# A change to a kernel

A Trainium2 kernel in raw Bass. Each change is traced through the code before it is run; then its result is given, and at the end why.

## The inputs

From the reference program:

~~~python
D_MODEL = 2048
BATCH = 1
SEQ = 256
DEPTH = 1
POOL_WIDTH = D_MODEL // 2
POOL_WINDOWS = (2, 4, 8, 16)
POOL_GROUP = POOL_WIDTH // len(POOL_WINDOWS)
LRU_WIDTH = D_MODEL // 2
LRU_HEADS = 8
LRU_HEAD_DIM = LRU_WIDTH // LRU_HEADS
CONV_WIDTH = 4
LRU_C = 8.0
MIX_WIDTH = POOL_WIDTH + LRU_WIDTH
IN_PROJ_WIDTH = POOL_WIDTH + 2 * LRU_WIDTH
PEER_HEADS = 8
PEER_N_KEYS = 128
PEER_N_EXPERTS = PEER_N_KEYS * PEER_N_KEYS
PEER_D_KEY = 256
PEER_HALF = PEER_D_KEY // 2
PEER_TOPK = 16
PEER_CHUNK = 128
EPS = 1e-6
CHUNK = 64
Q_BLOCK = 128
SB_HEADS = 8
SB_HEAD_DIM = 128
D_SB = SB_HEADS * SB_HEAD_DIM
D_CONV = D_MODEL // 2
CONV_WIDTH_2 = 31
D_FF = 4 * D_MODEL
IN_SPLITS = (D_SB, D_SB, D_SB, D_CONV, D_CONV, D_MODEL, D_MODEL)
D_IN = sum(IN_SPLITS)
_drawn_inputs = setup_inputs
def setup_inputs(seed=0):
    out = dict(first_inputs(seed))
    for name, value in second_inputs(seed + 1).items():
        if name != "x":
            out[name + "_2"] = value
    return out
def setup_inputs(seed=0):
    import zlib
    import numpy as np
    out = dict(_drawn_inputs(seed))
    spreads = {}
    factors = {'pool_b': 3.428,
     'gate_a_b': 22.026,
     'gate_x_b': 21.4,
     'g_pre_mix_2': 3.081,
     'g_conv_ln_2': 46.533,
     'b_conv_ln_2': 44.447,
     'g_post_mix_2': 10.321,
     'g_pre_mlp_2': 32.573,
     'g_post_mlp_2': 62.31,
     'b_in_2': 4.02,
     'b_dw_2': 5.443}
    for name, (base, spread) in spreads.items():
        noise = np.random.default_rng([zlib.crc32(name.encode()), seed]).standard_normal(out[name].shape)
        drawn = base * np.exp(spread * noise) if base else spread * noise
        out[name] = __import__('jax').numpy.asarray(drawn.astype(out[name].dtype))
    for name, factor in factors.items():
        out[name] = (out[name] * factor).astype(out[name].dtype)
    return out
~~~

## The kernel

This version passes the check below. Parts that the changes do not touch are left out, as marked.

~~~python
from contextlib import ExitStack
import concourse.bass as bass
from concourse import mybir
from concourse.alu_op_type import AluOpType as ALU
F32 = mybir.dt.float32
F32R = mybir.dt.float32r
BF16 = mybir.dt.bfloat16
U32 = mybir.dt.uint32
ACT = mybir.ActivationFunctionType
AX = mybir.AxisListType
T = 256
NRAW = 8
# ... lines 13 to 15 left out
COLS = [("g1", 16), ("pool_b", 8), ("pool_scale", 8), ("conv_w", 32), ("conv_b", 8), ("gab", 8), ("gxb", 8),
        ("lam", 8), ("g2", 16), ("gf", 16), ("gpm", 16), ("b_in", 72), ("w_dw", 8 * TAPS), ("b_dw", 8),
# ... lines 18 to 25 left out
LX, PL, GT, OT, WQ = 0, 8, 16, 24, 40
KEPT = 8
UB = [56 + 16 * c for c in range(KEPT)] + [56 + 32 * c for c in range(KEPT, 8)]
VB = [56 + 16 * KEPT + 16 * c for c in range(KEPT)] + [b + 16 for b in UB[KEPT:]]
F0, SG, MG, YO = 312, 352, 384, 400
M0 = 416
UPB = [M0 + 32 * c for c in range(4)]
DNB = [M0 + 16 + 32 * c for c in range(4)]
GROUPS = {LX: 3, VB[0]: 2, M0: 3}
# ... lines 35 to 37 left out
def stage_of(u):
    if u < PL:
        return "lx", u, 0
    if u < GT:
        return "pl", u - PL, 0
    if u < OT:
        return "gt", u - GT, 0
    if u < WQ:
        return "ot", u - OT, 0
    if u < UB[0]:
        return "wq", u - WQ, 0
    if u < F0:
# ... lines 50 to 54 left out
    if u < SG:
        j, w = divmod(u - F0, 5)
        return ("gb", "ga", "qkv", "qkv", "qkv")[w], j, w - 2
    if u < MG:
        return "sg", (u - SG) // 2, (u - SG) % 2
    if u < YO:
        return "mg", u - MG, 0
    if u < M0:
        return "yo", u - YO, 0
    c, j = divmod(u - M0, 32)
# ... lines 65 to 67 left out
for _u in range(N):
    if _u in GROUPS:
        HALVES += [(_u + _n, _p) for _p in range(2) for _n in range(GROUPS[_u])]
    elif _u not in INSIDE:
# ... lines 72 to 74 left out
for _h, (_u, _p) in enumerate(HALVES):
    POS[_u][_p] = _h
BANK = [u + max(0, min(u, YO) - MG) for u in range(N + 1)]
SCALE_V = list(range(OT)) + list(range(UB[0], VB[0])) + list(range(F0, MG))
SCALED = []
_n = [0, 0]
for _u in range(N):
    _n[_u in SCALE_V] += STAGE[_u][0] in ("lx", "pl", "gt", "wq", "u", "gb", "ga", "qkv", "sg")
    SCALED.append(_n[_u in SCALE_V])
TSQ = []
_n = 0
for _u in range(N):
    TSQ.append(_n)
    _n += {"gt": 1, "ot": 1, "wq": 1, "u": 1, "gb": 1, "ga": 1, "qkv": 1, "sg": 1, "mg": 2, "up": 1}.get(STAGE[_u][0], 0)
    if _u == F0 - 1:
        NORM_TS = _n
        _n += 1
MIX = ((0, 1), (1, 2), (2, 4), (4, 6), (6, 8), (8, 10), (10, 12), (12, 14), (14, 16))
MIX_POOL = (4, 7)
MIX_DVE = [n for n in range(len(MIX)) if n not in MIX_POOL]
MIX_OF = [n for n, (a, b) in enumerate(MIX) for _ in range(a, b)]
def evacuated_at(u):
    held = {0: 4, 1: 4, 2: 4, 3: 5, WQ: WQ + 2, F0: F0 + 3, F0 + 1: F0 + 3, M0: M0 + 3, M0 + 1: M0 + 3, M0 + 2: M0 + 4}
    return [w for w in range(max(0, u - 3), min(u, N)) if held.get(w, w + 1) == u]
def split_ahead(u):
    return [h for h in ((6,) if u == 0 else (2 * u + 5, 2 * u + 6)) if h < NH]
NARROW = (M0 - 1, N - 1)
# ... lines 102 to 108 stand in the diff
BETA_AT = {13: (0,), 15: (1,), 17: (2,), 18: (3,)}
SCAN_AT = {16: (0,), 17: (1,), 18: (2, 3), 19: (4, 5), 20: (6, 7)}
GATES_AT = {5: (0, 1), 6: (2,), 7: (3, 4), 8: (5, 6), 9: (7,)}
SPLIT_X = {0: (0, 1), 1: (2,), 7: (3, 4, 5)}
TAIL_END = [7, 13, 18, 22]
ROUNDS = [(t, h) for h in range(8) for t in range(2)]
TOP_AT, CAND_AT = {}, {}
for _u in range(WQ + 4, WQ + 22):
    if _u >= WQ + 6 and _u % 2 == 0:
        CAND_AT[(_u - WQ - 6) // 2] = len(TOP_AT) + len(CAND_AT)
    if _u == WQ + 4:
        TOP_AT[0] = len(TOP_AT) + len(CAND_AT)
    if _u < WQ + 19:
        TOP_AT[_u - WQ - 3] = len(TOP_AT) + len(CAND_AT)
AT0 = [F0 + 10 * a + 11 for a in range(4)]
AT_PE, AT_ACT, AT_DVE, AT_POOL = (1, 7, 10), (2, 3, 9, 11), (2, 4, 8), (5, 8)
PAIRED = list(range(F0 + 1, F0 + 5)) + [a + t + 1 for a in AT0 for t in AT_PE] + [SG + 21, SG + 25]
PHASED += [F0 + 5] + [a + t + 2 for a in AT0 for t in (1, 7)] + [AT0[3] + 12, SG + 22, SG + 26]
def attention_at(u, slots):
    return [(a, n) for n, t in enumerate(slots) for a in range(4) if u == AT0[a] + t]
SUM_AT = {SG: (1, 2, 3, 4), SG + 10: (5,), SG + 15: (6,), SG + 19: (7,)}
def silu_at(u):
    n = 2 * (u - SG - 26)
    return (n, n + 1) if 0 <= n < 8 else ()
TAPS_FIVE = range(SG + 4, SG + 9)
DW_READY = {u: sum(w in range(F0 + 1, SG, 5) for v in range(F0, u + 1) for w in evacuated_at(v)) for u in range(F0, MG)}
def build(nc, ins, out):
    ctx = ExitStack()
    with ctx:
# ... lines 138 to 154 left out
        ZA = sb("ZA", [128, 16, 512], F32R)
        X = sb("X", [128, 16, T])
# ... lines 157 to 218 left out
        def C(name, i=0):
            return col[:, COL0[name] + i:COL0[name] + i + 1]
# ... lines 221 to 230 left out
        s_gc, s_out = sem("s_gc"), sem("s_out")
# ... lines 232 to 235 left out
        s_zih, s_zi, s_zoh, s_zo, s_zch, s_zc, s_zmh, s_zm, s_zrh, s_zr, s_zfh, s_zf = (
            sem(n) for n in ("s_zih", "s_zi", "s_zoh", "s_zo", "s_zch", "s_zc", "s_zmh", "s_zm", "s_zrh", "s_zr", "s_zfh", "s_zf"))
        s_mean, s_root, s_rcp, s_sqr, s_acc = (sem(n) for n in ("s_mean", "s_root", "s_rcp", "s_sqr", "s_acc"))
        s_fo, s_pad, s_gpp, s_sqx, s_fs = (
            sem(n) for n in ("s_fo", "s_pad", "s_gpp", "s_sqx", "s_fs"))
# ... lines 241 to 249 left out
        s_xg, s_nfp, s_nfd, s_rc, s_xs = (
            sem(n) for n in ("s_xg", "s_nfp", "s_nfd", "s_rc", "s_xs"))
# ... lines 252 to 259 left out
        def weights(u, p):
            st, i, c = STAGE[u]
            ks = range(8 * p, 8 * p + 8)
            if st == "lx":
                return ins["w_in"][8 + i, p], ZA, ks
            if st == "pl":
                return ins["w_in"][2 * POOL_G[i // 2] + i % 2, p], ZA, ks
            if st == "gt":
                return ins["w_in"][16 + i, p], ZA, ks
            if st == "ot":
                return ins["w_out"][i, p], ZB, ks if p else OUT_ORDER
            if st == "wq":
                return ins["wq"][i, p], ZA, ks
            if st == "u":
                return ins["pu"][16 * c + i, p], ZA, ks
            if st == "v":
                return ins["pv"][i, 2 * c + p], ZB, ks
            if st == "gb":
                return ins["w_in2"][32 + i, p], ZA, ks
            if st == "ga":
                return ins["w_in2"][24 + i, p], ZA, ks
            if st == "qkv":
                return ins["w_in2"][8 * c + i, p], ZA, ks
            if st == "sg":
                return ins["w_in2"][40 + 16 * c + i, p], ZA, ks
            if st == "mg":
                return ins["w_sc"][i, p], ZB, ks
            if st == "yo":
                return ins["w_o"][i, p], ZA, ks
            if st == "up":
                return ins["w_up"][16 * c + i, p], ZA, ks
            return ins["w_down"][i, 2 * c + p], ZB, ks
        def scaled(u):
            return (s_scv if u in SCALE_V else s_scl), SCALED[u]
        def low_of(b):
            return b + 1 - sum(BANK[w] < b for w in NARROW)
        def mixed(n):
            a, b = MIX[n]
            if n in MIX_POOL:
                return U2[:, a:b, :]
            return MB[(1, 2, 0)[MIX_DVE.index(n) % 3]][:, 0:256 * (b - a)].rearrange("p (k t) -> p k t", k=b - a)
        def done(u, p=1):
            return POS[u][p] + 1
        xcut = (0, 1, 5, 10, 16)
        def spilled(u):
            n = u - UB[2]
            return s_hs[n % 4], 16 * (n // 4 + 1)
        def sync_program(sp_):
            for h, (u, p) in enumerate(HALVES):
                if h == 3:
                    sp_.wait_ge(s_x[2], 16)
                if h >= NRAW:
# ... lines 312 to 320 stand in the diff
                sp_.dma_start(out[:, 2 * n:2 * n + 2, :], X[:, 2 * n:2 * n + 2, :]).then_inc(s_out, 16)
            sp_.wait_ge(s_out, 128)
        def tensor_program(pe):
            def operand_ready(u, k):
                st, i, c = STAGE[u]
                if u == LX:
                    pe.wait_ge(s_zx, k + 1)
                elif u == OT and k < 8:
                    pe.wait_ge(s_zp, OUT_ORDER.index(k) + 1)
                elif u == OT:
                    pe.wait_ge(s_zg, k - 7)
                elif u == WQ:
                    pe.wait_ge(s_zh, k + 1)
                elif u in VB[:KEPT] and k % 2 == 0:
                    pe.wait_ge(s_za, 8 * c + k // 2 + 1)
                elif u in VB[KEPT:]:
                    pe.wait_ge(s_zu, 16 * (c - KEPT) + k + 1)
                elif u == F0:
                    pe.wait_ge(s_zi, k + 1)
                elif u == MG and k < 8:
                    pe.wait_ge(s_zo, k + 1)
                elif u == MG:
                    pe.wait_ge(s_zc, k - 7)
                elif u == YO:
                    pe.wait_ge(s_zm, k + 1)
                elif u == M0:
                    pe.wait_ge(s_zr, MIX_OF[k] + 1)
                elif u in DNB:
# ... lines 349 to 374 left out
            def half(u, p):
# ... lines 376 to 380 left out
                ks = list(enumerate(weights(u, p)[2]))
# ... lines 382 to 393 left out
            def group(u):
                units = range(u, u + GROUPS[u])
                for w in units:
                    bank_free(BANK[w])
                for p in range(2):
                    for n, k in enumerate(range(8 * p, 8 * p + 8)):
                        operand_ready(u, k)
                        for w in units:
# ... lines 402 to 432 left out
            def scores(i):
                M, S = MB[(14 + i) % 4], tS[TSQ[WQ + i] % 4]
# ... lines 435 to 440 left out
                pe.wait_ge(*scaled(WQ + i))
# ... lines 442 to 485 left out
            def last_norm():
                pair = [GB[(BANK[N - 1] + n + 1) % 4][:, :] for n in range(len(OUT_E))]
                def add(n, src, first):
                    k = slice(2 * OUT_E[n], 2 * OUT_E[n] + 2)
# ... lines 490 to 493 left out
                add(0, X, True)
# ... lines 495 to 501 left out
                add(1, X, True)
# ... lines 503 to 505 left out
                add(2, X, True)
                for n in range(len(OUT_E)):
                    pe.wait_ge(s_fm, n + 1)
                    add(n, Y, False).then_inc(s_last, 1)
            for u in range(N + 1):
                if u == M0:
# ... lines 512 to 517 left out
                elif u not in INSIDE:
# ... lines 519 to 527 left out
                if u == WQ + 1:
                    pe.wait_ge(s_pd, 8)
                    total(1, acc[0], None, (s_acc, 15)).then_inc(s_mean, 1)
                if u == WQ + 3:
                    scores(0)
                if WQ + 3 <= u < WQ + 18:
                    scores(u - WQ - 2)
                if u == F0 + 2:
                    total(2, acc[0], None, (s_acc, 45)).then_inc(s_mean, 1)
                    total(3, acc[1], None, (s_acc, 45)).then_inc(s_mean, 1)
                for a, step in attention_at(u, AT_PE):
                    attention(a, step)
                if u == SG + 20:
                    total(2, R1, None, (s_lns, 7)).then_inc(s_mean, 1)
                if u == SG + 24:
                    total(3, acc[0], None, (s_lnt, 3)).then_inc(s_mean, 1)
                if u == M0 + 14:
                    total(2, acc[0], None, (s_rss, 4)).then_inc(s_mean, 1)
        def walk(u, evac, prep):
            units, halves = evacuated_at(u), split_ahead(u)
            if u == M0:
                halves = []
# ... lines 550 to 555 stand in the diff
                    evac(n, 3)
# ... lines 557 to 562 stand in the diff
                for n, w in enumerate(units[:-1]):
                    for part in (1, 2, 3):
                        evac(w, part)
                    if n == 0:
                        for h in halves[1:]:
                            prep(h)
                halves = []
            if units:
                evac(units[-1], 1)
            for h in halves[:1]:
                prep(h)
            if units:
                evac(units[-1], 2)
            for h in halves[1:]:
                prep(h)
            if units:
                evac(units[-1], 3)
        def scalar_program(act):
            def prep(h):
                r, w = h % NRAW, h % NW
                act.wait_ge(s_raw[r], 16 * (h // NRAW + 1))
                if h >= NW:
                    act.wait_ge(s_mm, h - NW + 1)
                act.activation(hi[w][:, :, :], raw[r][:, :].rearrange("p (k n) -> p k n", k=8), ACT.Copy).then_inc(s_hi, 1)
            def low(u, n=0):
# ... lines 588 to 591 left out
                act.activation(tA[b % 3][:, :], GB[b % 4][:, 256:512], ACT.Copy).then_inc(s_low, 1)
            def evac(u, part):
                st, i, c = STAGE[u]
                b = tS[TSQ[u] % 4]
                if part == 1:
                    if u == M0 - 1:
                        prep(2 * M0 + 5)
                    if u not in NARROW:
                        low(u)
                if st == "gt" and part == 2:
                    act.wait_ge(*scaled(u))
                    act.activation(b[:, :], b[:, :], ACT.Gelu_apprx_tanh).then_inc(s_gel, 1)
                if st == "gt" and part == 3:
                    if i == 4:
                        act.wait_ge(s_scan, 8)
                    act.wait_ge(s_gm, i + 1)
                    act.activation(ZB[:, 8 + i, 0:256], b[:, :], ACT.Copy).then_inc(s_zgh, 1)
                if st == "ot" and part == 1:
                    act.wait_ge(s_xa, i + 1)
# ... lines 611 to 617 stand in the diff
                        act.wait_ge(s_key, 16)
                    if i == 0 and c == 1:
                        act.wait_ge(s_idx, 2)
                    act.wait_ge(*scaled(u))
                    act.activation((A1 if c else Y)[:, i, :], b[:, :], ACT.Gelu_apprx_tanh).then_inc(s_ag, 1)
                if st == "u" and 2 <= c < KEPT and part == 2:
                    act.wait_ge(*scaled(u))
                    act.activation(b[:, :], b[:, :], ACT.Gelu_apprx_tanh).then_inc(s_ag, 1)
                if st == "u" and 2 <= c < KEPT and part == 3:
                    act.wait_ge(s_ag, 16 * c + i + 1)
                    act.dma_start(hscr[c - 2][:, T * i:T * i + T], b[:, :]).then_inc(spilled(u)[0], 16)
                if st == "u" and c >= KEPT and part == 2:
                    act.wait_ge(*scaled(u))
                    act.activation(b[:, :], b[:, :], ACT.Gelu_apprx_tanh).then_inc(s_gl2, 1)
                if st == "u" and c >= KEPT and part == 3:
                    act.wait_ge(s_gm2, 16 * (c - KEPT) + i + 1)
                    act.wait_ge(s_mm, done(VB[c - 1] + 15, i // 8))
                    act.activation(ZB[:, i, 0:256], b[:, :], ACT.Copy).then_inc(s_zuh, 1)
                if st == "v" and c == 7 and part == 2:
                    act.wait_ge(s_join, BANK[u] + 1)
                    if i >= 2:
# ... lines 639 to 649 stand in the diff
                        act.wait_ge(s_mean, 4)
                    else:
                        act.wait_ge(s_glu, i - 1)
                    act.wait_ge(*scaled(u))
                    act.activation(acc[i % 2][:, :], b[:, :], ACT.Sigmoid, bias=C("b_in", 32 + i)).then_inc(s_sgl, 1)
                if st == "qkv" and part == 3:
                    if i >= 4:
                        act.wait_ge(s_qk, 2 * ((i - 4) // 2) + 2)
                    act.wait_ge(*scaled(u))
                    act.activation(qkv[:, i % 4, c, :], b[:, :], ACT.Identity, bias=C("b_in", 8 * c + i)).then_inc(s_qkv, 1)
                if st == "sg" and part == 3:
                    if c and i == 10:
                        act.wait_ge(s_dw, 8 * TAPS)
                    act.wait_ge(*scaled(u))
                    act.activation((SGC if c else SGS)[:, i, :], b[:, :], ACT.Sigmoid,
                                   bias=C("b_in", 40 + 16 * c + i)).then_inc(s_sig, 1)
                if st == "mg" and part == 1:
                    low(u, 1)
                if st == "mg" and part == 3:
                    act.wait_ge(s_mg, 3 * i + 3)
                    act.activation(ZA[:, i, 0:256], b[:, :], ACT.Copy).then_inc(s_zmh, 1)
# ... lines 671 to 675 left out
                if st == "yo" and i < 15 and part == 2:
                    act.activation(U2[:, i, :], Y[:, i, :], ACT.Copy, scale=gpp[:, i:i + 1]).then_inc(s_u, 1)
                    for k in ((0, 1) if i == 0 else (i + 1,)):
                        act.wait_ge(s_xs, k + 1)
                        act.activation(U1[:, k, :], X[:, k, :], ACT.Copy, scale=C("gpmlp", k)).then_inc(s_u, 1)
                    if i < 14:
                        act.activation(Y[:, i, :], Y[:, i, :], ACT.Copy, scale=C("gpost", i)).then_inc(s_yg, 1)
                if u == M0 - 1 and part == 1:
# ... lines 684 to 687 left out
                    act.activation(U2[:, i, :], G, ACT.Copy, scale=gpp[:, i:i + 1]).then_inc(s_u, 1)
                    act.wait_ge(s_mean, 7)
                    act.wait_ge(s_lnx, 1)
                    for r in (MB[3][:, 0:256], R2[:, :]):
                        act.activation(r, MB[0][:, 0:256], ACT.Sqrt, scale=1.0 / 2048, bias=C("eps")).then_inc(s_root, 1)
                    post_mix()
                if u == M0 - 1 and part == 2:
                    act.wait_ge(s_join, BANK[u] + 1)
                    for k in (14, 15):
                        act.activation(Y[:, k, :], Y[:, k, :], ACT.Copy, scale=C("gpost", k)).then_inc(s_yg, 1)
                if st == "up" and part == 3:
# ... lines 699 to 701 left out
                    act.activation(ZB[:, i, 0:256], b[:, :], ACT.Copy).then_inc(s_zfh, 1)
                if st == "dn" and c == 3 and part == 2:
                    act.wait_ge(s_join, BANK[u] + 1)
                    if i >= 2:
                        act.wait_ge(s_acc, min(i, 15) + 59)
                    act.activation(tQ[i % 2][:, :], Y[:, i, :], ACT.Square).then_inc(s_sqr, 1)
                    act.activation(Y[:, i, :], Y[:, i, :], ACT.Copy, scale=C("gpostmlp", i)).then_inc(s_yd, 1)
                    if i == 15:
                        act.wait_ge(s_mean, 9)
                        act.activation(rtok, MB[3][:, 0:2], ACT.Sqrt, scale=1.0 / 2048, bias=C("eps")).then_inc(s_root, 1)
                        act.wait_ge(s_last, 2)
                        act.activation(R1[:, :], GB[BANK[u] % 4][:, 0:256], ACT.Copy).then_inc(s_fo, 1)
                        for n, p in enumerate(OUT_E):
# ... lines 715 to 720 stand in the diff
                        act.wait_ge(s_pmp, 2 * MIX_POOL.index(n) + 2)
                    else:
                        act.wait_ge(s_pmd, 2 * MIX_DVE.index(n) + 2)
                    act.activation(ZA[:, a:b, 0:256], mixed(n), ACT.Copy).then_inc(s_zrh, 1)
                    if n == 6:
                        prep(2 * M0 + 6)
            def gate_split(c, part):
                for n in range(4 * part, 4 * part + 4):
                    if c:
                        act.wait_ge(s_mm, done(VB[c] - 1, part))
                    act.wait_ge(s_gta, 4 * c + n // 2 + 1)
                    act.activation(ZB[:, 2 * n:2 * n + 2, 0:256], HB[c % 2][:, 2 * n:2 * n + 2, :], ACT.Copy).then_inc(s_zah, 1)
            def gates(j):
# ... lines 734 to 737 left out
                act.activation(rg[:, j, :], M[:, 0:256], ACT.Sigmoid, bias=C("gab", j)).then_inc(s_sg, 1)
                act.activation(ig[:, j, :], M[:, 256:512], ACT.Sigmoid, bias=C("gxb", j)).then_inc(s_sg, 1)
            def pool_split(n):
                for mi in range(2):
                    act.wait_ge(s_pd, 2 * n + mi + 1)
                    act.activation(ZB[:, 2 * POOL_G[n] + mi, 0:256], tQ[mi][:, :], ACT.Copy).then_inc(s_zph, 1)
            def decay(j0):
                for j in range(j0, j0 + 4):
                    act.wait_ge(s_sg, 2 * j + 2)
                    act.wait_ge(s_spd, 4)
                    act.activation(S1[:, j, :], rg[:, j, :], ACT.Tanh, scale=sp4[:, 2, j:j + 1]).then_inc(s_dec, 1)
                    act.activation(rg[:, j, :], rg[:, j, :], ACT.Exp, scale=sp4[:, 1, j:j + 1]).then_inc(s_dec, 1)
# ... lines 750 to 762 left out
            def attention(a, step):
                h0, Z, S = 2 * a, zs[a % 2], sp[a % 2]
                if step == 0:
                    for n in range(2):
                        act.wait_ge(s_qk, h0 + n + 1)
                        act.activation(Z[:, n, :], MB[1 + n][:, 0:384], ACT.Copy, scale=128 ** -0.5).then_inc(s_zt, 1)
                if step == 1:
# ... lines 770 to 774 left out
                    act.activation(S[:, :, :], S[:, :, :], ACT.Exp, scale=-1.0).then_inc(s_spx, 1)
# ... lines 776 to 780 left out
                if step == 3:
                    act.wait_ge(s_avm, a + 1)
                    act.activation(O[:, h0:h0 + 2, :].rearrange("p h t -> p (h t)"), MB[1][:, :], ACT.Copy).then_inc(s_av, 1)
            act.wait_ge(s_gpp, 1)
            act.activation(warm[:, :], warm[:, :], ACT.Copy)
            for i in range(4):
                act.dma_start(X[:, xcut[i]:xcut[i + 1], :], ins["xT"][:, xcut[i]:xcut[i + 1], :]).then_inc(s_x[i], 16)
# ... lines 788 to 792 left out
            for k in range(16):
                if k in xcut:
                    act.wait_ge(s_x[xcut.index(k)], 16)
                act.activation(ZA[:, k, 0:256], X[:, k, :], ACT.Copy, scale=C("g1", k)).then_inc(s_zxh, 1)
                for h in SPLIT_X.get(k, ()):
                    prep(h)
            def squares(i):
                act.activation(sqx[:, 4 * i:4 * i + 4, :], X[:, 4 * i:4 * i + 4, :], ACT.Square).then_inc(s_sqx, 1)
            squares(0)
            squares(1)
            for u in range(N + 1):
                if u in VB[1:KEPT]:
                    gate_split(VB.index(u), 0)
                if u in VB[:KEPT]:
                    gate_split(VB.index(u), 1)
                walk(u, evac, prep)
                if u == VB[0] - 1:
                    gate_split(0, 0)
                if u == F0:
                    act.wait_ge(s_mm, done(F0 - 1))
                    act.dma_start(mask[:, :], ins["con"][:, CEND:CEND + 384]).then_inc(s_mn, 16)
                    act.dma_start(neg[:, :], ins["con"][:, CEND + 384:CEND + 768]).then_inc(s_mn, 16)
                if WQ + 3 <= u < WQ + 19:
                    clear_g(u - WQ - 3)
# ... lines 817 to 823 left out
                if u == 3:
                    act.wait_ge(s_mean, 1)
                    act.activation(R1[:, :], MB[0][:, 0:256], ACT.Sqrt, scale=1.0 / 2048, bias=C("eps")).then_inc(s_root, 1)
# ... lines 827 to 830 left out
                if u == 5:
# ... lines 832 to 834 left out
                    act.activation(sp4[:, 0, :], sp4[:, 0, :], ACT.Exp, scale=-1.0).then_inc(s_spa, 1)
# ... lines 836 to 848 left out
                if u == WQ + 1:
                    act.wait_ge(s_mean, 2)
                    act.activation(R2[:, :], MB[1][:, 0:256], ACT.Sqrt, scale=1.0 / 2048, bias=C("eps")).then_inc(s_root, 1)
                if u == WQ + 2:
                    act.activation(io16[:, :].rearrange("p (a k) -> p a k", a=16), iota16.unsqueeze(2).broadcast_to([128, 16, 16]),
                                   ACT.Copy).then_inc(s_ifx, 1)
                if u in (60, 61, 63, 65):
                    n = (60, 61, 63, 65).index(u)
# ... lines 857 to 860 left out
                    act.activation(fxs[n % 2][:, :, :, :], If[:, t, :, half, :].unsqueeze(3).broadcast_to([128, 8, 16, 16]),
                                   ACT.Copy).then_inc(s_ifx, 1)
# ... lines 863 to 880 left out
                if u == F0 + 2:
                    act.wait_ge(s_mean, 3)
                    act.activation(R3[:, :], MB[2][:, 0:256], ACT.Sqrt, scale=1.0 / 2048, bias=C("eps")).then_inc(s_root, 1)
                    act.wait_ge(s_nfd, 1)
                    b = tS[NORM_TS % 4]
                    act.activation(b[:, :], b[:, :], ACT.Sqrt, scale=1.0 / 2048, bias=C("eps")).then_inc(s_root, 1)
                for a, step in attention_at(u, AT_ACT):
                    attention(a, step)
                if u in (SG + 12, SG + 13):
                    for j in range(4 * (u - SG - 12), 4 * (u - SG - 12) + 4):
                        act.wait_ge(s_av, 4)
                        act.activation(ZB[:, j, 0:256], O[:, j, :], ACT.Copy).then_inc(s_zoh, 1)
                if u == SG + 22:
# ... lines 894 to 896 left out
                if u == SG + 24:
                    act.wait_ge(s_mean, 6)
                    act.activation(R1[:, :], MB[3][:, 0:256], ACT.Sqrt, scale=1.0 / 1024, bias=C("eps")).then_inc(s_root, 1)
                for j in silu_at(u - 1):
                    act.wait_ge(s_sil, j + 1)
                    act.activation(ZB[:, 8 + j, 0:256], CV[:, j, :], ACT.Copy).then_inc(s_zch, 1)
                for j in silu_at(u):
                    act.wait_ge(s_lnx, 1)
                    act.activation(O[:, j, :], CV[:, j, :], ACT.Sigmoid, scale=C("gcl", j), bias=C("bcl", j)).then_inc(s_sgm, 1)
                    act.wait_ge(s_sgm, 2 * j + 1)
                    act.activation(CV[:, j, :], CV[:, j, :], ACT.Identity, scale=C("gcl", j), bias=C("bcl", j)).then_inc(s_sgm, 1)
                if u in (M0 - 3, M0 + 125):
                    act.wait_ge(s_gpp, 2)
                    act.activation(warm[:, :], gpp[:, 0:1], ACT.Sqrt, scale=0.0)
                if u == M0 + 10:
                    for n in range(4):
# ... lines 913 to 916 left out
                        act.activation(Y[:, 4 * n:4 * n + 4, :], X[:, 4 * n:4 * n + 4, :], ACT.Square).then_inc(s_rsq, 1)
        def vector_program(dve):
            def prep(h):
                r, w = h % NRAW, h % NW
                dve.wait_ge(s_hi, h + 1)
                dve.tensor_tensor(lo[r][:, :, :], raw[r][:, :].rearrange("p (k n) -> p k n", k=8),
                                  hi[w][:, :, :].bitcast(F32), ALU.subtract).then_inc(s_lo, 1)
# ... lines 924 to 927 left out
            def scale(u, b, R):
                dve.wait_ge(s_join, BANK[u] + 1)
                dve.tensor_tensor(b, b, R[:, :], ALU.mult).then_inc(s_scv, 1)
            def ring_free(q):
# ... lines 932 to 936 left out
                w = max(v for v in range(N) if TSQ[v] <= q - 4 and STAGE[v][0] not in ("lx", "pl", "v", "yo", "dn"))
                st, i, c = STAGE[w]
                if st == "ot":
                    dve.wait_ge(s_xa, i + 1)
                elif st == "wq":
                    dve.wait_ge(s_key, i + 1)
                elif st == "u" and c < 2:
                    dve.wait_ge(s_ag, 16 * c + i + 1)
                elif st == "u" and c < KEPT:
                    dve.wait_ge(*spilled(w))
                elif st == "gb":
                    dve.wait_ge(s_sgl, i + 1)
                elif st == "qkv":
                    dve.wait_ge(s_qkv, 3 * i + c + 1)
                elif st == "sg":
                    dve.wait_ge(s_sig, 2 * i + c + 1)
                elif st == "mg" and q - 4 > TSQ[w]:
                    dve.wait_ge(s_mg, 3 * i + 3)
            def evac(u, part):
# ... lines 956 to 961 left out
                    join(u, XL[i % 2][:, 3:259])
                if st == "lx" and part == 2:
                    x = XL[i % 2]
                    if i == 0:
                        dve.wait_ge(s_rcp, 1)
                    scale(u, x[:, 3:259], R1)
                    dve.wait_ge(*scaled(u))
                    dve.tensor_scalar(XC[:, i, :], x[:, 0:256], C("conv_w", i), C("conv_b", i), ALU.mult,
                                      ALU.add).then_inc(s_cv, 1)
                    for k in range(1, 4):
                        dve.wait_ge(s_cv, 4 * i + k)
                        dve.scalar_tensor_tensor(out=XC[:, i, :], in0=x[:, k:k + 256], scalar=C("conv_w", 8 * k + i),
                                                 in1=XC[:, i, :], op0=ALU.mult, op1=ALU.add).then_inc(s_cv, 1)
# ... lines 975 to 981 stand in the diff
                    join(u, b[:, :])
                if st == "gt" and part == 1:
                    scale(u, b[:, :], R1)
                if st == "gt" and part == 2:
# ... lines 986 to 992 stand in the diff
                if st == "gt" and part == 3:
# ... lines 994 to 1000 stand in the diff
                if st == "u" and c >= KEPT and part == 3:
                    dve.wait_ge(s_zuh, 16 * (c - KEPT) + i + 1)
                    dve.tensor_tensor(ZB[:, i, 256:512], b[:, :], ZB[:, i, 0:256].bitcast(F32),
                                      ALU.subtract).then_inc(s_zu, 1)
# ... lines 1005 to 1011 stand in the diff
                if st == "ga" and part == 2:
                    dve.wait_ge(*scaled(u))
                    dve.wait_ge(s_sgl, i + 1)
                    if i == 0:
                        dve.wait_ge(s_ucp, 5)
                    dve.scalar_tensor_tensor(out=UC[i % 5][:, 30:286], in0=b[:, :], scalar=C("b_in", 24 + i),
                                             in1=acc[i % 2][:, :], op0=ALU.add, op1=ALU.mult).then_inc(s_glu, 1)
                if st == "mg" and part == 1:
                    ring_free(q + 1)
                    join(u, tS[(q + 1) % 4][:, :], 1)
                if st == "mg" and part == 3:
                    dve.wait_ge(s_zmh, i + 1)
                    dve.tensor_tensor(ZA[:, i, 256:512], b[:, :], ZA[:, i, 0:256].bitcast(F32),
                                      ALU.subtract).then_inc(s_zm, 1)
                if u == M0 - 1 and part == 1:
                    prep(2 * M0 + 5)
                if st == "yo" and i < 15 and part == 1:
                    join(u, Y[:, i, :])
                if u == M0 - 1 and part == 1:
# ... lines 1031 to 1042 left out
                if st == "dn" and u < N - 1 and part == 1:
                    if c:
                        dve.wait_ge(s_dy, 16 * (c - 1) + i + 1)
                    elif i == 0:
# ... lines 1047 to 1054 left out
            def post_mix():
                def lows(n):
                    a, b = MIX[n]
                    dve.wait_ge(s_zrh, n + 1)
                    dve.tensor_tensor(ZA[:, a:b, 256:512], mixed(n), ZA[:, a:b, 0:256].bitcast(F32),
                                      ALU.subtract).then_inc(s_zr, 1)
                dve.wait_ge(s_root, 6)
                for n, (a, b) in enumerate(MIX):
                    if n not in MIX_POOL:
                        m = MIX_DVE.index(n)
# ... lines 1065 to 1073 left out
                    if n == 6:
                        prep(2 * M0 + 6)
                lows(8)
                dve.wait_ge(s_u, 32)
                dve.tensor_copy(Y[:, 15, :], GB[BANK[M0 - 1] % 4][:, 0:256]).then_inc(s_join, 1)
# ... lines 1079 to 1101 left out
            def pool_dense(n):
                M = MB[(n + 1) % 4]
                dve.wait_ge(s_pmm, n + 1)
                for mi in range(2):
                    k = 2 * POOL_G[n] + mi
                    dve.tensor_scalar(tQ[mi][:, :], M[:, 256 * mi:256 * mi + 256], C("pool_b", k), C("pool_scale", k),
# ... lines 1108 to 1113 left out
            def top16(srcs, vals, idxs, width, sem_, at, last):
                R = [mr[t][:, 0:width] for t in range(2)]
# ... lines 1116 to 1181 left out
            def gathered(n):
                t, half = divmod(n, 2)
                e = eqs[n % 2]
                for m, w in enumerate((8, 4, 2)):
# ... lines 1186 to 1192 left out
            def token_column():
# ... lines 1194 to 1196 left out
                dve.tensor_reduce(tcol[:, 0:1], IXF[:, 0, :], AX.X, ALU.add).then_inc(s_ixa, 1)
# ... lines 1198 to 1209 left out
            def softmax(t, step):
# ... lines 1211 to 1214 left out
                else:
                    dve.wait_ge(s_sfe, t + 1)
                    dve.tensor_reduce(sm[:, t, 0:8], g3, AX.X, ALU.add).then_inc(s_sfn, 1)
# ... lines 1218 to 1228 left out
            def depthwise(first, count):
                for x in range(first, min(first + count, 8 * TAPS)):
                    j, k = divmod(x, TAPS)
                    b, w = UC[j % 5], C("w_dw", 8 * k + j)
                    if k == 0:
                        dve.wait_ge(s_glu, j + 1)
                        dve.tensor_scalar(CV[:, j, :], b[:, 0:256], w, C("b_dw", j), ALU.mult, ALU.add).then_inc(s_dw, 1)
                    else:
                        dve.wait_ge(s_dw, x)
                        dve.scalar_tensor_tensor(out=CV[:, j, :], in0=b[:, k:k + 256], scalar=w, in1=CV[:, j, :],
                                                 op0=ALU.mult, op1=ALU.add).then_inc(s_dw, 1)
# ... lines 1240 to 1254 left out
            dve.memset(warm[:, :], 0.0).then_inc(s_gpp, 1)
            for k in range(16):
                dve.wait_ge(s_zxh, k + 1)
                dve.scalar_tensor_tensor(out=ZA[:, k, 256:512], in0=X[:, k, :], scalar=C("g1", k),
                                         in1=ZA[:, k, 0:256].bitcast(F32), op0=ALU.mult, op1=ALU.subtract).then_inc(s_zx, 1)
                for h in SPLIT_X.get(k, ()):
                    prep(h)
            def squares_sum(p):
                dve.wait_ge(s_sqx, 2 * p + 2)
                for n, w in enumerate((4, 2, 1)):
                    a, b = sqx[:, 8 * p:8 * p + w, :], sqx[:, 8 * p + w:8 * p + 2 * w, :]
                    if n:
                        dve.wait_ge(s_fs, 3 * p + n)
# ... lines 1268 to 1273 stand in the diff
                    gate_split(VB.index(u), 1)
                walk(u, evac, prep)
                if u == VB[0] - 1:
                    gate_split(0, 0)
                if u in (0, 1):
                    squares_sum(u)
                if u == 2:
                    dve.wait_ge(s_con, 32)
                    dve.tensor_tensor(gpp[:, :], col[:, COL0["gpost"]:COL0["gpost"] + 16],
                                      col[:, COL0["gpmlp"]:COL0["gpmlp"] + 16], ALU.mult).then_inc(s_gpp, 1)
                if u == 61:
                    decode()
                if u == 3:
# ... lines 1287 to 1315 left out
                if u == WQ + 2:
                    token_column()
                if u == WQ + 1:
                    dve.wait_ge(s_root, 2)
                    dve.reciprocal(R2[:, :], R2[:, :]).then_inc(s_rcp, 1)
                if WQ + 6 <= u < WQ + 22 and u % 2 == 0:
                    cand((u - WQ - 6) // 2)
                if u == WQ + 4:
                    route(0)
                if WQ + 4 <= u < WQ + 19:
                    route(u - WQ - 3)
# ... lines 1327 to 1330 left out
                    softmax(1, 0)
                if u in (63, 66):
                    softmax((u - 63) // 3, 1)
                if u == F0 + 2:
                    b = tS[NORM_TS % 4]
                    dve.wait_ge(s_root, 3)
                    dve.reciprocal(R3[:, :], R3[:, :]).then_inc(s_rcp, 1)
                    dve.wait_ge(s_mean, 4)
                    dve.wait_ge(s_nfp, 1)
                    dve.tensor_tensor(b[:, :], MB[3][:, 0:256], b[:, :], ALU.mult).then_inc(s_nfd, 1)
                    dve.wait_ge(s_root, 4)
                    dve.reciprocal(b[:, :], b[:, :]).then_inc(s_rcp, 1)
                if F0 + 2 <= u < SG + 18:
# ... lines 1344 to 1351 stand in the diff
                if u in (SG + 12, SG + 13):
                    for j in range(4 * (u - SG - 12), 4 * (u - SG - 12) + 4):
                        dve.wait_ge(s_zoh, j + 1)
                        dve.tensor_tensor(ZB[:, j, 256:512], O[:, j, :], ZB[:, j, 0:256].bitcast(F32),
                                          ALU.subtract).then_inc(s_zo, 1)
                if u == SG + 20:
                    dve.wait_ge(s_mean, 5)
                    dve.tensor_scalar(R1[:, :], MB[2][:, 0:256], 1.0 / 1024, None, ALU.mult).then_inc(s_lnu, 1)
                if u == SG + 21:
                    dve.wait_ge(s_lnu, 1)
                    dve.tensor_tensor(CV[:, :, :], CV[:, :, :], over(R1, 8), ALU.subtract).then_inc(s_lnc, 1)
                if u == SG + 23:
                    dve.wait_ge(s_lnq, 1)
# ... lines 1365 to 1370 left out
                if u == SG + 24:
                    dve.wait_ge(s_root, 5)
                    dve.reciprocal(R1[:, :], R1[:, :]).then_inc(s_rcp, 1)
                if u == SG + 25:
# ... lines 1375 to 1380 left out
                if MG <= u < YO:
                    dve.tensor_tensor(X[:, u - MG, :], X[:, u - MG, :], R3[:, :], ALU.mult).then_inc(s_xs, 1)
                if u == M0 + 2:
                    dve.reciprocal(R1[:, :], R2[:, :]).then_inc(s_rcp, 1)
                if M0 + 5 <= u < M0 + 9:
                    n = u - M0 - 5
                    k = slice(4 * n, 4 * n + 4)
                    dve.wait_ge(s_rcp, 6)
                    dve.wait_ge(s_yg, 4 * n + 4)
                    dve.tensor_tensor(Y[:, k, :], Y[:, k, :], over(R1, 4), ALU.mult).then_inc(s_rsd, 1)
                    if n == 3:
                        dve.wait_ge(s_rsd, 4)
                        dve.tensor_tensor(X[:, k, :], X[:, k, :], Y[:, k, :], ALU.add).then_inc(s_rsd, 1)
                if u == M0 + 11:
                    dve.wait_ge(s_rsq, 4)
                    dve.tensor_tensor(Y[:, 0:8, :], Y[:, 0:8, :], Y[:, 8:16, :], ALU.add).then_inc(s_rss, 1)
                if u == M0 + 12:
                    dve.wait_ge(s_rss, 1)
                    dve.tensor_tensor(Y[:, 0:4, :], Y[:, 0:4, :], Y[:, 4:8, :], ALU.add).then_inc(s_rss, 1)
                    dve.wait_ge(s_rss, 2)
# ... lines 1401 to 1407 stand in the diff
                    dve.wait_ge(s_rn, 2)
                    dve.tensor_tensor(R3[:, :], R3[:, :], R2[:, :], ALU.mult).then_inc(s_rn, 1)
                    dve.wait_ge(s_rn, 3)
                    dve.scalar_tensor_tensor(out=R3[:, :], in0=R3[:, :], scalar=C("eps16"), in1=R3[:, :], op0=ALU.mult,
                                             op1=ALU.mult).then_inc(s_rn, 1)
            dve.wait_ge(s_yd, 16)
            dve.wait_ge(s_last, 1)
            root = over(MB[2][:, 0:256], 2)
            for n in OUT_E:
                k = slice(2 * n, 2 * n + 2)
                dve.tensor_tensor(Y[:, k, :], Y[:, k, :], root, ALU.mult).then_inc(s_fm, 1)
            for m, n in enumerate(OUT_D):
                k = slice(2 * n, 2 * n + 2)
                P = MB[(0, 1, 3)[m]][:, :].rearrange("p (k t) -> p k t", k=2)
                dve.tensor_tensor(P, Y[:, k, :], root, ALU.mult).then_inc(s_fm, 1)
            for m, n in enumerate(OUT_D):
                k = slice(2 * n, 2 * n + 2)
                P = MB[(0, 1, 3)[m]][:, :].rearrange("p (k t) -> p k t", k=2)
                dve.wait_ge(s_fm, len(OUT_E) + m + 1)
                dve.tensor_tensor(X[:, k, :], X[:, k, :], P, ALU.add).then_inc(s_fd, 1)
        def pool_program(pool):
            def scale(u, b, R):
                pool.wait_ge(s_join, BANK[u] + 1)
                pool.tensor_tensor(b, b, R[:, :], ALU.mult).then_inc(s_scl, 1)
            def evac(u, part):
# ... lines 1433 to 1435 left out
                if st == "ot" and part == 1:
                    pool.wait_ge(s_join, BANK[u] + 1)
                    pool.tensor_tensor(X[:, i, :], b[:, :], X[:, i, :], ALU.add).then_inc(s_xa, 1)
# ... lines 1439 to 1443 left out
                if st in ("wq", "u") and u not in SCALE_V and part == 1:
                    if u == WQ:
                        pool.wait_ge(s_rcp, 2)
                    scale(u, b[:, :], R2)
# ... lines 1448 to 1452 left out
                if st == "v" and part == 1:
                    t = tA[BANK[u] % 3]
                    pool.wait_ge(s_low, low_of(BANK[u]))
                    pool.tensor_tensor(t[:, :], t[:, :], X[:, i, :], ALU.add).then_inc(s_vx, 1)
# ... lines 1457 to 1478 left out
                if u == M0 - 1 and part == 1:
                    pool.wait_ge(s_root, 7)
                    for n in MIX_POOL:
                        a, e = MIX[n]
                        pool.tensor_tensor(U1[:, a:e, :], U1[:, a:e, :], over(R2, e - a), ALU.mult).then_inc(s_pmp, 1)
                        pool.wait_ge(s_pmp, 2 * MIX_POOL.index(n) + 1)
# ... lines 1485 to 1520 left out
            for u in range(N + 1):
                walk(u, evac, lambda h: None)
                if u == F0:
# ... lines 1524 to 1526 left out
                if WQ + 5 <= u < WQ + 21 and u % 2 == 1:
                    h = (u - WQ - 5) // 2
# ... lines 1529 to 1541 left out
                if u == WQ + 1:
# ... lines 1543 to 1551 left out
                if u == F0 + 2:
# ... lines 1553 to 1578 left out
                if M0 + 5 <= u < M0 + 8:
                    n = u - M0 - 5
                    k = slice(4 * n, 4 * n + 4)
                    pool.wait_ge(s_rsd, n + 1)
                    pool.tensor_tensor(X[:, k, :], X[:, k, :], Y[:, k, :], ALU.add).then_inc(s_rsp, 1)
            pool.wait_ge(s_yd, 16)
            pool.wait_ge(s_fo, 1)
            for m, n in enumerate(OUT_P):
# ... lines 1587 to 1589 left out
                pool.tensor_tensor(X[:, k, :], X[:, k, :], Y[:, k, :], ALU.add).then_inc(s_fp, 1)
# ... lines 1591 to 1609 left out
def _constants(np):
# ... lines 1611 to 1617 left out
    for g, w in enumerate((2, 4, 8, 16)):
        c[:, CRC + 16 * g:CRC + 16 * g + 16] = 1.0 / np.minimum(np.arange(1, 17), w).astype(f)
    before = (i[:, None] < i[None, :]).astype(f)
# ... lines 1621 to 1624 left out
def kernel(**inputs):
# ... lines 1626 to 1631 left out
    named = {"g1": v["norm1_g"], "pool_b": v["pool_b"], "pool_scale": v["pool_scale"], "conv_w": v["conv_w"],
             "conv_b": v["conv_b"], "gab": v["gate_a_b"], "gxb": v["gate_x_b"], "lam": v["lru_lambda"],
             "g2": v["norm2_g"], "gf": v["norm_f_g"], "gpm": v["g_pre_mix_2"], "b_in": v["b_in_2"],
# ... lines 1635 to 1668 left out
~~~

## The check

Each version is built for the chip and then run in the instruction-level simulator with its race detector on. The run must end, and the outputs must be finite and agree with the reference within bounds. A version can fail by a data race, a semaphore race, a deadlock, NaN or inf, wrong values, a read of memory that it has not written, or a refusal by the build. The simulator fills memory that was never written with NaN and refuses most reads of bytes that still belong to an earlier tile.

## Change 1, to the kernel above

~~~diff
--- before.py
+++ after.py
@@ -102,7 +102,7 @@
 PHASED = [19, OT + 1, VB[0] + 2] + UB[KEPT:] + [v + 1 for v in VB[1:]] + [MG, YO + 1, M0 + 3, M0 + 5, M0 + 17, M0 + 19] + [
     u for c in range(1, 4) for u in (UPB[c], DNB[c] + 1)]
 OUT_E, OUT_D, OUT_P = (0, 1, 2), (3, 4, 5), (6, 7)
-OUT_PAIRS = (0, 1, 6, 2, 3, 4, 5, 7)
+OUT_PAIRS = (6, 3, 4, 5, 7)
 ROUTE_AT = {61: ((0, 0),), 62: ((1, 0), (2, 0), (3, 0)), 63: ((0, 1), (1, 1)), 64: ((2, 1), (3, 1), (0, 2)),
             65: ((1, 2), (2, 2), (3, 2)), 66: ((0, 3),), 67: ((1, 3), (2, 3), (3, 3))}
 INPUT_AT = {9: (0, 1, 2), 11: (3,)}
@@ -312,9 +312,7 @@
                     sp_.wait_ge(s_mm, h - NRAW + 1)
                 sp_.dma_start(raw[h % NRAW][:, :], weights(u, p)[0]).then_inc(s_raw[h % NRAW], 16)
             for n in OUT_PAIRS:
-                if n in OUT_E:
-                    sp_.wait_ge(s_fo, OUT_E.index(n) + 2)
-                elif n in OUT_P:
+                if n in OUT_P:
                     sp_.wait_ge(s_fp, 2 * OUT_P.index(n) + 2)
                 else:
                     sp_.wait_ge(s_fd, OUT_D.index(n) + 1)
@@ -550,6 +548,9 @@
             if u == 3:
                 evac(0, 1)
                 evac(1, 1)
+            if u == F0 + 2:
+                evac(F0, 1)
+                evac(F0 + 1, 1)
             if u == 4:
                 for n in (0, 1):
                     evac(n, 2)
@@ -557,6 +558,13 @@
                     if n == 0:
                         prep(halves[0])
                 units, halves = [2], halves[1:]
+            if u == F0 + 3:
+                for n in (F0, F0 + 1):
+                    evac(n, 2)
+                    evac(n, 3)
+                    if n == F0:
+                        prep(halves[0])
+                units, halves = [F0 + 2], halves[1:]
             if len(units) > 1:
                 for h in halves[:1]:
                     prep(h)
@@ -611,7 +619,7 @@
                     if i >= 3:
                         act.wait_ge(s_acc, i - 2)
                     act.activation((tQ[(i - 1) % 2] if i else acc[0])[:, :], X[:, i, :], ACT.Square).then_inc(s_sqr, 1)
-                if st == "ot" and part == 3:
+                if st == "ot" and part == (1 if i == 15 else 3):
                     act.activation(ZA[:, i, 0:256], X[:, i, :], ACT.Copy, scale=C("g2", i)).then_inc(s_zhh, 1)
                 if st == "u" and c < 2 and part == 3:
                     if i == 0 and c == 0:
@@ -639,11 +647,14 @@
                         act.wait_ge(s_acc, 2 * i + 12)
                     act.activation((tQ[0] if i else acc[0])[:, :], X[:, i, :], ACT.Square).then_inc(s_sqr, 1)
                     act.activation(X[:, i, :], X[:, i, :], ACT.Copy, scale=C("gf", i)).then_inc(s_xg, 1)
+                    if i == 15:
+                        act.wait_ge(s_xg, i + 1)
+                        act.activation(ZA[:, i, 0:256], X[:, i, :], ACT.Copy, scale=C("gpm", i)).then_inc(s_zih, 1)
                     if i >= 2:
                         act.wait_ge(s_acc, 2 * i + 13)
                     act.wait_ge(s_xg, i + 1)
                     act.activation((tQ[1] if i else acc[1])[:, :], X[:, i, :], ACT.Square).then_inc(s_sqr, 1)
-                if st == "v" and c == 7 and part == 3:
+                if st == "v" and c == 7 and i < 15 and part == 3:
                     act.activation(ZA[:, i, 0:256], X[:, i, :], ACT.Copy, scale=C("gpm", i)).then_inc(s_zih, 1)
                 if st == "gb" and part == 3:
                     if i < 2:
@@ -715,6 +726,9 @@
                             act.wait_ge(s_last, n + 3)
                             act.activation(X[:, 2 * p:2 * p + 2, :].rearrange("p k t -> p (k t)"),
                                            GB[(BANK[N - 1] + n + 1) % 4][:, :], ACT.Copy).then_inc(s_fo, 1)
+                        for n, p in enumerate(OUT_E):
+                            act.wait_ge(s_fo, n + 2)
+                            act.dma_start(out[:, 2 * p:2 * p + 2, :], X[:, 2 * p:2 * p + 2, :]).then_inc(s_out, 16)
             def post_mix():
                 for n, (a, b) in enumerate(MIX):
                     if n in MIX_POOL:
@@ -975,7 +989,7 @@
                 if st == "pl" and part == 1:
                     join(u, UP[(i // 2) % 2][:, i % 2, 16:272])
                     scale(u, UP[(i // 2) % 2][:, i % 2, 16:272], R1)
-                if st == "pl" and part == 2 and i % 2 == 1:
+                if st == "pl" and part == (1 if i == 1 else 2) and i % 2 == 1:
                     pool_tail(i // 2, u)
                 if st in ("gt", "ot", "wq", "u", "gb", "ga", "qkv", "sg", "mg", "up") and part == 1:
                     ring_free(q)
@@ -986,7 +1000,7 @@
                     dve.wait_ge(s_gel, i + 1)
                     dve.wait_ge(s_scan, i + 1)
                     dve.tensor_tensor(b[:, :], b[:, :], XC[:, i, :], ALU.mult).then_inc(s_gm, 1)
-                if u in SCALE_V and u >= WQ and part == 1:
+                if u in SCALE_V and u >= WQ and part == (2 if u in (F0, F0 + 1) else 1):
                     if u == F0:
                         dve.wait_ge(s_rc, 1)
                     scale(u, b[:, :], R2)
@@ -994,7 +1008,7 @@
                     dve.wait_ge(s_zgh, i + 1)
                     dve.tensor_tensor(ZB[:, 8 + i, 256:512], b[:, :], ZB[:, 8 + i, 0:256].bitcast(F32),
                                       ALU.subtract).then_inc(s_zg, 1)
-                if st == "ot" and part == 3:
+                if st == "ot" and part == (1 if i == 15 else 3):
                     dve.wait_ge(s_zhh, i + 1)
                     dve.scalar_tensor_tensor(out=ZA[:, i, 256:512], in0=X[:, i, :], scalar=C("g2", i),
                                              in1=ZA[:, i, 0:256].bitcast(F32), op0=ALU.mult, op1=ALU.subtract).then_inc(s_zh, 1)
@@ -1005,7 +1019,7 @@
                 if st == "v" and part == 1:
                     dve.wait_ge(s_vx, 16 * c + i + 1)
                     join(u, X[:, i, :])
-                if st == "v" and c == 7 and part == 3:
+                if st == "v" and c == 7 and part == (1 if i == 15 else 3):
                     dve.wait_ge(s_zih, i + 1)
                     dve.scalar_tensor_tensor(out=ZA[:, i, 256:512], in0=X[:, i, :], scalar=C("gpm", i),
                                              in1=ZA[:, i, 0:256].bitcast(F32), op0=ALU.mult, op1=ALU.subtract).then_inc(s_zi, 1)
@@ -1268,6 +1282,8 @@
                     dve.tensor_tensor(a if w > 1 else tQ[p][:, :].unsqueeze(1), a, b, ALU.add).then_inc(s_fs, 1)
             taps = 0
             for u in range(N + 1):
+                if u == SG + 19:
+                    depthwise(taps, 1000)
                 if u in VB[1:KEPT]:
                     gate_split(VB.index(u), 0)
                 if u in VB[:KEPT]:
@@ -1344,8 +1360,8 @@
                     n = min(4 if AT0[0] <= u < SG + 12 and u not in TAPS_FIVE else 5, TAPS * DW_READY[u] - taps)
                     depthwise(taps, n)
                     taps += n
-                if u in (SG + 18, SG + 19):
-                    depthwise(taps, 5 if u == SG + 18 else 1000)
+                if u == SG + 18:
+                    depthwise(taps, 5)
                     taps += 5
                 for a, step in attention_at(u, AT_DVE):
                     attention(a, step)
@@ -1401,7 +1417,7 @@
                     dve.tensor_tensor(Y[:, 0:2, :], Y[:, 0:2, :], Y[:, 2:4, :], ALU.add).then_inc(s_rss, 1)
                     dve.wait_ge(s_rss, 3)
                     dve.tensor_tensor(acc[0][:, :], Y[:, 0, :], Y[:, 1, :], ALU.add).then_inc(s_rss, 1)
-                if u == M0 + 15:
+                if u == M0 + 18:
                     dve.wait_ge(s_mean, 8)
                     dve.tensor_scalar(R3[:, :], MB[2][:, 0:256], 1.0 / 2048, C("eps"), ALU.mult, ALU.add).then_inc(s_rn, 1)
                     dve.tensor_tensor(R2[:, :], R2[:, :], R2[:, :], ALU.mult).then_inc(s_rn, 1)
~~~

### Trace

1. The hunks in order.
 a. `OUT_PAIRS` loses 0, 1, 2, so SyncE no longer stores them.
 b. SyncE drops the `s_fo` waits.
 c. `walk` at `F0 + 2` runs part 1 of units F0 and F0+1.
 d. `walk` at `F0 + 3` runs their parts 2 and 3.
 e. ScalarE `ot` with i = 15 writes ZA hi in part 1 (`s_zhh`).
 f. ScalarE `v`, c = 7, i = 15 writes ZA hi inside part 2 (`s_zih`).
 g. ScalarE issues three output DMAs on `s_out`.
 h. VectorE `pl` with i = 1 calls `pool_tail` in part 1.
 i. `scale` for F0 and F0+1 moves to part 2 (`s_scv`).
 j. VectorE `ot` and `v` with i = 15 write ZA lo in part 1.
 k. The last `depthwise` moves ahead of `walk` at SG+19.
 l. The R2/R3 chain on `s_rn` moves from M0+15 to M0+18.

2. Output stores. SyncE now stores 6, 3, 4, 5, 7, and ScalarE stores 0, 1, 2. That is eight DMAs of 16, so `sp_.wait_ge(s_out, 128)` needs every one. Two queues add to one semaphore, and the Trainium skill warns that a shared DMA semaphore can pass an intermediate wait early. The only printed wait on it is the full total, so no partial count is read.

3. Does the ScalarE store read X before its copy lands? The R1 copy takes `s_fo` to 1, and the copies of n = 0, 1, 2 take it to 2, 3, 4. Each store follows `act.wait_ge(s_fo, n + 2)`: 2, 3, 4. These are the values SyncE waited for. PE's reads of X in `add` come before `s_last`, on which the copies wait. Closed.

4. The early part 1. F0 = 312, and `held` gives F0 and F0+1 the value F0+3. `evacuated_at(F0+2)` is empty, and `evacuated_at(F0+3)` is [312, 313, 314]. So at 314 part 1 runs for 312 and 313. At 315 parts 2 and 3 of each run, then `units = [314]`. Each part of each unit runs once, and joins stay in order 312, 313, 314, so the `s_join` thresholds BANK+1 hold.

5. Are the two matmuls issued by then, and can the early join stop PE? Units 312 and 313 precede PE step 314. PE needs nothing from VectorE's post-walk code at 314 to finish them. `total(2)` and `total(3)` follow unit 314 and use MB[2] and MB[3], while the joins read the GB banks. Unit 312's operands need `s_zi`, whose last count, 16, is produced at walk 312. Banks are released earlier than before, in the same order.

6. Ring slots. NORM_TS is taken at F0-1, so `TSQ[F0]` is NORM_TS+1 and F0+1 has NORM_TS+2. The norm's slot NORM_TS%4 is thus different from both early joins. The slots' former owners are `u` units of c = 7: with KEPT = 8 these are units 168 to 183, spilled before the v phase, and `ring_free` waits on `spilled(w)`. The head of `ring_free` is left out; the printed arithmetic shows no overlap.

7. Does `scale` use an unfinished R2, or count out of order? At 315 VectorE runs part 2 of 312 after `dve.wait_ge(s_rc, 1)`, then part 2 of 313, then part 1 of 314, which is outside `(F0, F0 + 1)`. `SCALED` counts in that order. Within part 2 of `ga`, the `scale` block stands before the `ga` block, whose `wait_ge(*scaled(u))` can therefore be met. Its other wait, `s_sgl` 1, comes from ScalarE part 3 of 312, which waits on scaled(312) and `s_mean` 4. ScalarE runs that before its part 2 of 313. No cycle.

8. The preps at 315. The halves are 635 and 636. 635 is prepped after unit 312, and `halves[1:]` leaves 636 for the final block. On both ScalarE and VectorE the order stays 635, 636, so `s_hi` and `s_lo` stay indexed. PE at step 314 needs neither half.

9. `ot`, i = 15. On ScalarE, part 1 waits `s_xa` 16, squares, then writes ZA hi. On VectorE, part 1 first joins, then waits `s_zhh` 16. Pool adds into X after `s_join`. The chain is low, join, Pool add, ZA hi, ZA lo, and no member waits on a later one. ZA rows 0 to 14 were already being replaced in the same phase, in which PE reads ZB.

10. `v`, i = 15. ScalarE part 2 squares X, writes X times `gf` (`s_xg` to 16), waits `s_xg` 16, then writes ZA hi (`s_zih` to 16), then squares X again. VectorE part 1 joins, then waits `s_zih` 16. Can this deadlock, since ScalarE preps half 2·312+5 = 629 between its parts 1 and 2?

11. That prep waits for half 629-NW. Unit 312's second half is 625 and needs `s_zi` 16, so trouble needs NW ≤ 4. NW is left out. Before the change, ScalarE prepped 630 as well ahead of writing `s_zih` 16; the same reasoning there needs 630-NW ≤ 624, NW ≥ 6, for the run to end, and the stated pass gives that. Now 629-NW is at most 623, a `v` half. ScalarE's `s_acc` waits, 42 and 43, concern squares of i = 14 (15 + 28 = 43), made one walk earlier. The question closes.

12. `pool_tail(0, 9)`. In part 1 the join and `scale` precede it in text. Its body is left out; it takes `u`. It passes only `prep(25)` on its own queue, and ScalarE's prep does not wait for that subtraction first. Nothing printed makes a cycle, but waits within it are unseen.

13. `depthwise(taps, 1000)` at SG+19 uses the `taps` left by SG+18, capped at 8·TAPS. Its printed waits are `s_glu` j+1, completed before SG, and its own `s_dw`. ScalarE's `wait_ge(s_dw, 8 * TAPS)` belongs to unit SG+21, evacuated later. No tap is skipped or doubled.

14. The R3 chain. It still waits `s_mean` 8, made by PE at M0+14. Could VectorE itself wait for `s_rn` at M0+17, where `dn` c = 0, i = 0 is evacuated? The branch `elif i == 0` is left out. The printed formula, eps16 times R3 squared, fits an epsilon term for the closing norm, used only near the end, and `dn` joins into Y unscaled. The printed lines show no rewrite of MB[2] or R2 in those three steps.

15. Weighing. No certain fault was found. The riskiest new access is the early join of 312 and 313 into tS at F0+2, closed by the slot offsets from NORM_TS and `ring_free`. VectorE's part 1 wait on `s_zih` is closed by the half counts. What remains is the unseen `pool_tail` body and the unseen users of `s_rn`. The forecast is a pass.

Verdict before the run: it passes the check (chance of passing: 82 in 100).

### Result

The version passed the check. It also gave the right result on a Trainium2 chip.

## Why change 1 passed

A near version failed with a data race:

~~~text
RaceCondition: Single-core race (core 0)
READ(X) without proper synchronization with prior op WRITE(X) which is Activation instruction #1458, but this READ is only synchronized with Activation instructions through #1455.
Prior Instruction I-6127 : ACT Activation out=[dt.float32@X_set+3840:[[4096, 128], [1, 256]]] in=[dt.float32@X_set+3840:[[4096, 128], [1, 256]], 0, dt.float32@col_set+127:[[538, 128], [1, 1]], 0] func=ActivationFunctionType.Copy  update:S[s_xg]++1
[cut]
~~~

From that version to this one:

~~~diff
--- before.py
+++ after.py
@@ -649,4 +649,5 @@
                     act.activation(X[:, i, :], X[:, i, :], ACT.Copy, scale=C("gf", i)).then_inc(s_xg, 1)
                     if i == 15:
+                        act.wait_ge(s_xg, i + 1)
                         act.activation(ZA[:, i, 0:256], X[:, i, :], ACT.Copy, scale=C("gpm", i)).then_inc(s_zih, 1)
                     if i >= 2:
~~~

The easiest place to break is unit 311, the last `v` unit (c = 7, i = 15). Its ZA write moves from part 3 into part 2, directly behind the ScalarE activation that overwrites `X[:, 15, :]` with its `gf`-scaled value. The new `gpm` copy reads that row on the same engine.

`act.wait_ge(s_xg, i + 1)` holds it. That activation raises `s_xg` to 16, and the wait asks for 16. VectorE's moved part 1 then reads X only after `s_zih` reaches 16, so it lies behind the same chain.

The near version lacks this one line. Its message names the write: Activation I-6127, X offset 3840 = 15 × 256, incrementing `s_xg`. It reports a later read of X ordered only through Activation #1455, while the write is #1458. The reader is cut off; it is likely the `gpm` copy, the first printed read behind the write.

The deciding rule is not spelled out in the message: on ScalarE and VectorE, a place in the engine's queue does not make an earlier result visible. The Trainium skill's page on ScalarE says back-to-back ACTIVATEs overlap by about 93 ns. Its VectorE page measured stale same-engine reads without a semaphore. Before the change, the ZA copy stood in part 3, behind the second square's own `act.wait_ge(s_xg, i + 1)`.

The trace in hindsight. The forecast was right. Step 10 decided it: it records that ScalarE "waits `s_xg` 16" before writing ZA hi. It tested that place only for deadlock, and did not say that the same-engine read would race without the wait. Step 15 ranked the early join of 312 and 313 as riskiest instead.

Step 7 has a gap: it gives `s_sgl` 1 as the `ga` block's other wait, but unit 313 has i = 0, so the block also runs `dve.wait_ge(s_ucp, 5)`, whose producer is not printed. Step 6 rested on the left-out head of `ring_free`, step 11 on the unprinted NW and hidden `s_acc` increments, step 12 on the body of `pool_tail`, and step 14 on a guess about who uses `s_rn`. The pass settles these doubts for this run in the simulator, and the chip's result was right too.

To carry over. When a ScalarE instruction is moved up beside the one that writes its input, check that a wait on the writer's completion still stands between them, because the wait that protected it may stand further down.
